# A change to a kernel

A Trainium2 kernel in raw Bass. Each change is traced through the code before it is run; then its result is given, and at the end why.

## The inputs

From the reference program:

~~~python
D_MODEL = 1024
BATCH = 1
SEQ = 1024
DEPTH = 1
GRID_W = 64
CTX_LEN = 256
D_SSD = D_MODEL
SSD_HEADDIM = 64
SSD_HEADS = D_SSD // SSD_HEADDIM
SSD_GROUPS = 4
SSD_HEADS_PER_GROUP = SSD_HEADS // SSD_GROUPS
SSD_STATE = 128
CONV_W = 5
CHUNK = 128
CONV_DIM = D_SSD + 2 * SSD_GROUPS * SSD_STATE
D_FOURIER = D_MODEL // 2
FOURIER_GROUPS = 4
FOURIER_CH = D_FOURIER // FOURIER_GROUPS
D_MIX = D_SSD + D_FOURIER
D_PROJ = D_SSD + CONV_DIM + 2 * SSD_HEADS + D_FOURIER
N_EXPERT_GROUPS = 4
EXPERTS_PER_GROUP = 8
N_EXPERTS = N_EXPERT_GROUPS * EXPERTS_PER_GROUP
TOP_K_INNER = 2
D_EXPERT = D_MODEL // 2
EXPERT_BLOCK = 128
EPS = 1e-6
SSM_WIDTH = D_MODEL // 2
SSM_GROUP_CH = 16
SSM_GROUPS = SSM_WIDTH // SSM_GROUP_CH
SSM_STATE = 64
SGU_WIDTH = D_MODEL // 2
SGU_HEADS = 8
SGU_HEAD_DIM = SGU_WIDTH // SGU_HEADS
SGU_CHUNK = 128
IN_WIDTH = SSM_WIDTH + 2 * SGU_WIDTH
N_GROUPS = 4
N_EXPERTS_2 = N_GROUPS * EXPERTS_PER_GROUP
TOP_K = 2
D_FF_EXPERT = D_MODEL // 2
def setup_inputs(seed=0):
    out = dict(first_inputs(seed))
    for name, value in second_inputs(seed + 1).items():
        if name != "x":
            out[name + "_2"] = value
    return out
def setup_inputs(seed=0):
    import zlib
    import numpy as np
    out = dict(_drawn_inputs(seed))
    spreads = {}
    factors = {}
    for name, (base, spread) in spreads.items():
        noise = np.random.default_rng([zlib.crc32(name.encode()), seed]).standard_normal(out[name].shape)
        drawn = base * np.exp(spread * noise) if base else spread * noise
        out[name] = jnp.asarray(drawn.astype(out[name].dtype))
    for name, factor in factors.items():
        out[name] = (out[name] * factor).astype(out[name].dtype)
    return out
~~~

## The kernel

This version passes the check below. Parts that the changes do not touch are left out, as marked.

~~~python
import math
from contextlib import ExitStack
import concourse.bass as bass
from concourse import mybir
P = 128
D = 1024
SEQ = 1024
T = SEQ // P
J = D // P
N_EXPERTS = 32
SB = 64
PAIR = P + SB
# ... lines 13 to 32 left out
def moe_phase(nc, tag, x_in, mod, norm_w, w_rg, b_rg, w_re, b_re, w_gate, w_up, w_down, yrows, pool_dma, keep):
    xr_dram = nc.dram_tensor(f"{tag}_xr", (SEQ, D), F32, kind="Internal").ap()
    blk_dram = nc.dram_tensor(f"{tag}_blk", (1, 4 * NPAIR), I32, kind="Internal").ap()
    x_t = x_in.rearrange("(t p) d -> t p d", p=P)
# ... lines 37 to 39 left out
    NF = w_gate.shape[2]
# ... lines 41 to 43 left out
    with ExitStack() as ctx:
        def sb(name, shape, dt=F32):
            return ctx.enter_context(nc.sbuf_tensor(f"{tag}_{name}", shape, dt))
        def sem(name):
            return ctx.enter_context(nc.semaphore(f"{tag}_{name}"))
# ... lines 49 to 68 left out
        with ExitStack() as c2:
# ... lines 70 to 103 left out
            sg = sb2("sg", [P, T])
# ... lines 105 to 159 left out
            s_st = sem("st")
# ... lines 161 to 477 left out
def mixed_moe(nc, tag, mix, mod, norm_w, w_rg, b_rg, w_re, b_re, w_gate, w_up, w_down, final_w, x_out, yrows, pool_dma):
    xr_dram = nc.dram_tensor(f"{tag}_xr", (SEQ, D), F32, kind="Internal").ap()
    blk_dram = nc.dram_tensor(f"{tag}_blk", (1, 4 * NPAIR), I32, kind="Internal").ap()
    out_t = x_out.rearrange("(t p) d -> t p d", p=P)
# ... lines 482 to 484 left out
    NF = w_gate.shape[2]
# ... lines 486 to 488 left out
    with ExitStack() as ctx:
        def sb(name, shape, dt=F32):
            return ctx.enter_context(nc.sbuf_tensor(f"{tag}_{name}", shape, dt))
        def sem(name):
            return ctx.enter_context(nc.semaphore(f"{tag}_{name}"))
        X = sb("X", [P, T, D])
# ... lines 495 to 516 left out
        with ExitStack() as c2:
# ... lines 518 to 526 left out
            sg, de, e2, den, posf = (sb2(n, [P, T]) for n in ("sg", "de", "e2", "den", "posf"))
# ... lines 528 to 562 left out
            s_mm, s_y, s_sq, s_var, s_rstd, s_sqrt, s_xm, s_xs = (sem(k) for k in ("mm", "y", "sq", "var", "rstd", "sqrt", "xm", "xs"))
# ... lines 564 to 568 left out
            mix_load, mix_residual, mix_high, mix_low, mix_first, mix_tile, mix_evict, K, shares = programs(
# ... lines 570 to 899 left out
def mixed_output(nc, m_dram, w_v, x_rows, gate):
    K, R = D // P, 4
    def alloc(to, tag):
        wh, wl = (to.enter_context(nc.sbuf_tensor(f"{tag}_{n}", [P, K, D], F32R)) for n in ("wh", "wl"))
        mh, ml = (to.enter_context(nc.sbuf_tensor(f"{tag}_{n}", [P, K, SEQ], F32R)) for n in ("mh", "ml"))
        grow = to.enter_context(nc.sbuf_tensor(f"{tag}_grow", [P, D], F32))
        return (wh, wl, mh, ml, grow), 4 * (2 * K * D + 2 * K * SEQ + D)
    def programs(nc, tag, ctx, sem, mixed, ring, X, acc, s_mm, s_y, s_x):
        wh, wl, mh, ml, grow = mixed
        s_raw = [sem(f"raw{r}") for r in range(R)]
        s_hi, s_lo, s_g, s_t = (sem(k) for k in ("hi", "lo", "sg", "st2"))
        units = []
# ... lines 912 to 932 left out
        def step(t, k):
            x_h, x_l = mh[:, k, t * P:(t + 1) * P], ml[:, k, t * P:(t + 1) * P]
            for c in range(2):
                o, cs = acc[:, t % 2, c * 512:(c + 1) * 512], slice(c * 512, (c + 1) * 512)
# ... lines 937 to 963 left out
def moe_tail(nc, tag, sem, X, x_a, ident, ss, rstd, gate1, gate2, pos1, pos2, yrows, s_ga, final_w, out_t):
    NF = D // 2
    with ExitStack() as c2:
# ... lines 967 to 974 left out
        acc = c2.enter_context(nc.psum_tensor(f"{tag}_cacc", [P, 4, D], F32))
        s_mm = sem("cmm")
        s_row = sem("row")
        s_a = sem("a")
        s_sd = sem("sd")
        s_cm = sem("cm")
        s_q = sem("q")
        s_k = sem("k")
# ... lines 983 to 1050 left out
def expert_pairs(nc, tag, w_a, w_b, s_wa, s_wb, wide, idx_w, piece_b, NE, NF, xr_dram, xr_half, blk_dram, yrows, ident, s_xb, sem, idx_a, idx_b, x_a, x_b, g2):
# ... lines 1052 to 1055 left out
    with ExitStack() as ctx:
        def sb(name, shape, dt=F32):
            return ctx.enter_context(nc.sbuf_tensor(f"{tag}_{name}", shape, dt))
# ... lines 1059 to 1076 left out
        s_used = sem("used")
# ... lines 1078 to 1082 left out
        s_wh, s_wl, s_ring, s_xTh, s_hTl = (sem(k) for k in ("wh", "wl", "ring", "xTh", "hTl"))
# ... lines 1084 to 1087 left out
        with nc.Block() as block:
# ... lines 1089 to 1136 left out
            def _(pe):
# ... lines 1138 to 1151 left out
                def up_a(i, out, u):
                    for h in range(2):
                        w_h, w_l = (w[:, h, :].rearrange("p (j f) -> p j f", f=NF) for w in (ring_h, ring_l))
# ... lines 1155 to 1173 left out
                def down_a(i, h):
                    w_h, w_l = (w[:, h, :].rearrange("p (c d) -> p c d", d=D) for w in (ring_h, ring_l))
# ... lines 1176 to 1325 left out
        self.engine, self.semaphore, self.n = engine, semaphore, 0
# ... lines 1327 to 1331 left out
def mod_phase(nc, rows, w, b, out):
    G3 = out.shape[1] // 512 // NQ4
    n_r = len(rows)
    R = 6
    with ExitStack() as ctx:
        cs = ctx.enter_context(nc.sbuf_tensor("mod_c", [P, n_r, J], F32))
        sg = ctx.enter_context(nc.sbuf_tensor("mod_s", [P, n_r, J], F32))
        row = ctx.enter_context(nc.sbuf_tensor("mod_r", [P, G3, 512], F32))
        ring = ctx.enter_context(nc.sbuf_tensor("mod_ring", [P, R, NQ4, 512], F32))
        acc = ctx.enter_context(nc.psum_tensor("mod_acc", [P, G3, 512], F32))
        s_w = [ctx.enter_context(nc.semaphore(f"mod_w{r}")) for r in range(R)]
        s_c, s_b, s_silu, s_mm, s_row, s_out = (ctx.enter_context(nc.semaphore(f"mod_{k}"))
# ... lines 1344 to 1385 left out
def mod_tiles(nc, ctx, parts, acc):
    R = 5
# ... lines 1388 to 1390 left out
    cs = ctx.enter_context(nc.sbuf_tensor("mt_c", [P, len(parts), J], F32))
    sg = ctx.enter_context(nc.sbuf_tensor("mt_s", [P, len(parts), J], F32))
    row = ctx.enter_context(nc.sbuf_tensor("mt_row", [P, NG, 512], F32))
    ring = ctx.enter_context(nc.sbuf_tensor("mt_ring", [P, R, NQ4, 512], F32))
    s_w = [ctx.enter_context(nc.semaphore(f"mt_w{r}")) for r in range(R)]
    s_c, s_b, s_mm, s_row, s_out = (ctx.enter_context(nc.semaphore(f"mt_{k}"))
# ... lines 1397 to 1446 left out
def mod_chunks(nc, ctx, tag, part, cs, sg, ring, macc, row, one):
    src, w, b, out = part
    R, NA, MC = ring.shape[1], macc.shape[1], ring.shape[2]
    n_c, n = w.shape[1] // MC, MC // NQ4
    s_w = [ctx.enter_context(nc.semaphore(f"{tag}_w{r}")) for r in range(R)]
    s_c, s_b, s_f, s_sum, s_e, s_out = (ctx.enter_context(nc.semaphore(f"{tag}_{k}")) for k in ("c", "b", "f", "sum", "e", "out"))
# ... lines 1453 to 1499 left out
H, G, HD, NS, CW = 16, 4, 64, 128, 5
# ... lines 1501 to 1506 left out
def mixer1_in(nc, x_t, c_t, mod, norm1, w_v, conv_w, conv_b, ssd_norm, dt_bias, a_log, ident, masks, cwb, bT, cT,
# ... lines 1508 to 1529 left out
    with ExitStack() as ctx:
        def sb(name, shape, dt_=F32):
            return ctx.enter_context(nc.sbuf_tensor(f"xp_{name}", shape, dt_))
        def sem(name):
            return ctx.enter_context(nc.semaphore(f"xp_{name}"))
        xh, xl = sb("xh", [P, J, TT * P], F32R), sb("xl", [P, J, TT * P], F32R)
        raw = sb("raw", [P, 2, J, P])
        wh, wl = sb("wh", [P, 2, J, P], F32R), sb("wl", [P, 2, J, P], F32R)
# ... lines 1538 to 1555 left out
        with ExitStack() as conv_only:
            def cb(name, shape):
                return conv_only.enter_context(nc.sbuf_tensor(f"xp_{name}", shape, F32))
# ... lines 1559 to 1568 left out
        acc = ctx.enter_context(nc.psum_tensor("xp_acc", [P, 4, 512], F32))
        pt2 = pt[:, :, :].rearrange("p (r a) (b c) -> p r (a b) c", r=2, c=P)
        s_x = [sem(f"x{r}") for r in range(4)]
        s_raw = [sem(f"raw{r}") for r in range(2)]
# ... lines 1573 to 1576 left out
        s_sq, s_var, s_sd, s_rstd, s_xs, s_tr, s_nev, s_th, s_tl = (
            sem(k) for k in ("sq", "var", "sd", "rstd", "xs", "tr", "nev", "th", "tl"))
        s_hi, s_lo, s_mm, s_ev, s_pad, s_cv, s_ch, s_xc, s_tq, s_te, s_link = (
            sem(k) for k in ("hi", "lo", "mm", "ev", "pad", "cv", "ch", "xc", "tq", "te", "link"))
# ... lines 1581 to 1594 left out
        with nc.Block() as block:
# ... lines 1596 to 1607 left out
            def _(sp):
                def weights(n):
                    c0, nc_ = columns(n)
                    if n >= 2:
                        sp.wait_ge(s_lo, n - 1)
                    sp.dma_start(raw[:, n % 2, :, 0:nc_], w_v[:, :, c0:c0 + nc_]).then_inc(s_raw[n % 2], 16)
# ... lines 1614 to 1624 left out
                for t in range(TT):
                    if t >= 4:
                        sp.wait_ge(s_xs, t - 3)
                    sp.dma_start(xin[:, t % 4, :], x_t[t] if t < T else c_t[t - T]).then_inc(s_x[t % 4], 16)
                    if t == 0:
                        for k in range(2):
                            for c, src in enumerate((norm1, mod[k, D:2 * D], mod[k, 0:D])):
# ... lines 1632 to 1659 left out
            def _(pe):
# ... lines 1661 to 1669 left out
                def product(n, g):
                    i, (a, w), m = at[n, g], PARTS[g], columns(n)[1]
                    pe.wait_ge(s_lo, n + 1)
# ... lines 1673 to 1677 left out
                    for j in range(J):
                        h, l = wh[:, n % 2, j, 0:m], wl[:, n % 2, j, 0:m]
# ... lines 1680 to 1682 left out
                    last.then_inc(s_mm, 1)
# ... lines 1684 to 1750 left out
            def _(act):
                def high(n):
                    m = columns(n)[1]
                    act.wait_ge(s_raw[n % 2], 16 * (n // 2 + 1))
                    nc.scalar.activation(wh[:, n % 2, :, 0:m], raw[:, n % 2, :, 0:m], ACT.Copy).then_inc(s_hi, 1)
                def drain(n, g):
                    i, (a, w) = at[n, g], PARTS[g]
                    act.wait_ge(s_mm, i + 1)
                    if n < NM:
# ... lines 1760 to 1765 left out
                        nc.scalar.activation(xpad[:, n % 2, o:o + w], acc[:, i % 4, 0:w], ACT.Copy).then_inc(s_ev, 1)
                    elif n == DT:
                        nc.scalar.activation(dtT[:, a:a + w], acc[0:2 * H, i % 4, 0:w], ACT.Copy).then_inc(s_ev, 1)
                    else:
# ... lines 1770 to 1772 left out
                        nc.scalar.activation(ob[:, o % RO, :], acc[:, i % 4, :], ACT.Silu if n < F0 else ACT.Copy).then_inc(s_ev, 1)
                        act.wait_ge(s_ev, i + 1)
                        d = z_dram[:, n - Z0, a:a + w] if n < F0 else f_dram[:, n - F0, a:a + w]
# ... lines 1776 to 1799 left out
                for t in range(TT + 3):
# ... lines 1801 to 1805 left out
                    if 0 < t <= TT:
# ... lines 1807 to 1810 left out
                        nc.scalar.activation(xs[:, v % 2, :], xin[:, v % 4, :], ACT.Copy, scale=rstd[:, v:v + 1]).then_inc(s_xs, 1)
                    if t < TT:
                        act.wait_ge(s_var, t + 1)
                        nc.scalar.activation(rstd[:, t:t + 1], ss[:, t:t + 1], ACT.Sqrt).then_inc(s_sd, 1)
                    if t in (2, 3):
                        high(t - 2)
                    if t > 2:
                        act.wait_ge(s_nev, t - 2)
                        nc.scalar.activation(xh[:, :, (t - 3) * P:(t - 2) * P], tv[:, (t - 3) % 2, :, :], ACT.Copy).then_inc(s_th, 1)
# ... lines 1820 to 1835 left out
            def _(v):
                def low(n):
                    m = columns(n)[1]
                    v.wait_ge(s_hi, n + 1)
                    nc.vector.tensor_tensor(wl[:, n % 2, :, 0:m], raw[:, n % 2, :, 0:m], wh[:, n % 2, :, 0:m].bitcast(F32),
                                            ALU.subtract).then_inc(s_lo, 1)
# ... lines 1842 to 1921 left out
                for t in range(TT + 3):
                    if t < TT:
                        v.wait_ge(s_sq, t + 1)
                        nc.vector.tensor_scalar(ss[:, t:t + 1], ss[:, t:t + 1], 1.0 / D, EPS, ALU.mult, ALU.add).then_inc(s_var, 1)
                        v.wait_ge(s_sd, t + 1)
# ... lines 1927 to 1962 left out
def ssd_scan(nc, masks, ident, xs_dram, b_dram, bT, cT, eend, etot, acs, lnd, a_dram, d_skip, z_dram, y_dram, ssq):
# ... lines 1964 to 1975 left out
    R = 3
    with ExitStack() as ctx:
        def sb(name, shape):
            return ctx.enter_context(nc.sbuf_tensor(f"ss_{name}", shape, F32))
        def ps(name, shape):
            return ctx.enter_context(nc.psum_tensor(f"ss_{name}", shape, F32))
        def sem(name):
            return ctx.enter_context(nc.semaphore(f"ss_{name}"))
        w = sb("w", [P, R, H, P])
        xr, br = sb("xr", [P, R, D]), sb("br", [P, R, G * NS])
# ... lines 1986 to 1992 left out
        cbm = sb("cbm", [P, G, P])
# ... lines 1994 to 1996 left out
        p_cb = ps("cb", [P, G, P])
# ... lines 1998 to 2005 left out
        s_in, s_b, s_r, s_e, s_ea, s_sq, s_xe, s_h, s_cbm, s_gm, s_yo, s_y, s_cb, s_o, s_st, s_dg, s_q, s_v, s_qe = (
            sem(k) for k in ("in", "b", "r", "e", "ea", "sq", "xe", "h", "cbm", "gm", "yo", "y", "cb", "o", "st", "dg", "q", "v", "qe"))
# ... lines 2008 to 2010 left out
        with nc.Block() as block:
            @block.sync
            def _(sp):
# ... lines 2014 to 2027 left out
                def gated_out(k):
                    n = nth[k]
                    sp.wait_ge(s_y, k + 1)
                    sp.dma_start(y_dram[:, :, tok(k)], yz[:, n % 2, :, :]).then_inc(s_yd[n % 2], 16)
# ... lines 2032 to 2059 left out
            def _(pe):
                def states(i):
# ... lines 2062 to 2064 left out
                    for g in range(G):
# ... lines 2066 to 2068 left out
                def products(k):
                    if k >= 1:
                        pe.wait_ge(s_cbm, k)
                    for g in range(G):
# ... lines 2073 to 2083 left out
                def within(k):
# ... lines 2085 to 2087 left out
                    if k >= 1:
                        pe.wait_ge(s_y, k)
# ... lines 2090 to 2121 left out
            def _(act):
# ... lines 2123 to 2130 left out
                def states_products(k):
# ... lines 2132 to 2134 left out
                    nc.scalar.activation(cbm[:, :, :], p_cb[:, :, :], ACT.Copy).then_inc(s_cbm, 1)
                def keep(k):
                    act.wait_ge(s_dg, k + 1)
                    nc.scalar.activation(ysb[:, jobs[lat[k]][1], :, :], p_y[:, :, :], ACT.Copy).then_inc(s_y, 1)
                def square(k):
                    n = nth[k]
                    act.wait_ge(s_y, k + 1)
# ... lines 2142 to 2156 left out
            def _(v):
# ... lines 2158 to 2176 left out
                def within(k):
                    v.wait_ge(s_cbm, k + 1)
                    v.wait_ge(s_e, k + 1)
                    x = w[:, k % R, :, :].rearrange("p (g r) l -> p g r l", g=G)
                    nc.vector.tensor_tensor(x, x, bc(cbm[:, :, :], HG, 2), ALU.mult).then_inc(s_gm, 1)
                def mean_square(n):
                    v.wait_ge(s_q, n + 1)
                    nc.vector.tensor_scalar(ssq[:, tok(close[n])], p_q[:, :], 1.0 / D, EPS, ALU.mult, ALU.add).then_inc(s_qe, 1)
# ... lines 2185 to 2201 left out
                for k in range(NK):
# ... lines 2203 to 2215 left out
                    if k in nth:
                        v.wait_ge(s_dg, k + 1)
                        n = nth[k]
                        v.wait_ge(s_z[n % 2], 16 * (n // 2 + 1))
                        if n >= 2:
                            v.wait_ge(s_yd[n % 2], 16 * (n // 2))
                            v.wait_ge(s_sq, n - 1)
                        link(nc.vector.tensor_tensor(ysb[:, c, :, :], p_y[:, :, :], ysb[:, c, :, :], ALU.add))
                        nc.vector.tensor_tensor(yz[:, n % 2, :, :], ysb[:, c, :, :], zb[:, n % 2, :, :], ALU.mult).then_inc(s_y, 1)
                    if k + 2 < NK:
# ... lines 2226 to 2232 stand in the diff
        def sb(name, shape):
            return ctx.enter_context(nc.sbuf_tensor(f"fo_{name}", shape, F32))
        def ps(name, shape):
            return ctx.enter_context(nc.psum_tensor(f"fo_{name}", shape, F32))
# ... lines 2237 to 2243 stand in the diff
        cw = sb("cw", [P, G, 2, P])
        ab = sb("ab", [P, 2, T, C])
        bb = sb("bb", [P, 2, T, C])
        p_u = ps("u", [P, 2, T // 2, 2, P])
        p_f = ps("f", [P, 2, T, P])
        p_m = p_u[:, 0, :, :, :].rearrange("p (a t) c n -> p a (t c n)", a=2)
        mod_clear, mod_load, mod_store, mod_silu, mod_products, mod_finish, n_mod = mod_tiles(nc, ctx, mod_parts, p_m)
        p_w = p_f[:, 0, :, :].rearrange("p (g a) c -> p g a c", a=2)
        s_in, s_rt, s_w, s_cw, s_u, s_ev, s_v, s_g, s_o, s_oe, s_ol = (
            sem(k) for k in ("in", "rt", "w", "cw", "u", "ev", "v", "g", "o", "oe", "ol"))
        s_f = [sem(f"f{g}") for g in range(G)]
        with nc.Block() as block:
# ... lines 2256 to 2262 stand in the diff
                sp.dma_start(wf[:, :, :], w_four.rearrange("g c d -> c g d")).then_inc(s_in, 16)
                for g in range(G):
# ... lines 2265 to 2270 stand in the diff
                pe.wait_ge(s_in, 32)
                for g in range(G):
                    for a in range(2):
                        last = nc.tensor.matmul(p_w[:, g, a, :], tab[:, a, :], wf[:, g, :], start=True, stop=True)
                last.then_inc(s_w, 1)
                pe.wait_ge(s_cw, 1)
                for g in range(G):
                    pe.wait_ge(s_f[g], 16)
                    for h in range(2):
                        u = 2 * g + h
                        if u >= 2:
                            pe.wait_ge(s_ev, 2 * (u - 1))
                        for i in range(T // 2):
                            t = h * (T // 2) + i
                            last = nc.tensor.matmul(p_u[:, u % 2, i, :, :], fT[:, g, t * P:(t + 1) * P], cw[:, g, :, :],
                                                    start=True, stop=True)
                        last.then_inc(s_u, 1)
                pe.wait_ge(s_ev, 4 * G - 2)
                mod_products(pe, 0, J)
                pe.wait_ge(s_rt, 16)
                for g in range(G):
                    pe.wait_ge(s_g, g * NB // G + 1)
# ... lines 2293 to 2301 left out
                    if g == 2:
                        mod_products(pe, 2 * J, 2 * J + 4)
                mod_products(pe, 2 * J + 4, n_mod)
            @block.scalar
            def _(act):
                mod_silu(act)
                for u in range(2 * G):
                    g, t = u // 2, slice(u % 2 * (T // 2), (u % 2 + 1) * (T // 2))
                    act.wait_ge(s_u, u + 1)
                    nc.scalar.activation(ab[:, 0, t, g * P:(g + 1) * P], p_u[:, u % 2, :, 0, :], ACT.Copy).then_inc(s_ev, 1)
                    nc.scalar.activation(ab[:, 1, t, g * P:(g + 1) * P], p_u[:, u % 2, :, 1, :], ACT.Copy, scale=-1.0).then_inc(s_ev, 1)
# ... lines 2313 to 2318 stand in the diff
                v.wait_ge(s_w, 1)
                nc.vector.tensor_copy(cw[:, :, :, :], p_w[:, :, :, :]).then_inc(s_cw, 1)
                re, im = 0, 1
                RT = 0.5 ** 0.5
                def tt(o, a, b, op):
                    return nc.vector.tensor_tensor(o, a, b, op)
                def butterflies(n):
                    v.wait_ge(s_ev, 4 * G // NB * (n + 1))
                    x, y = (z[:, :, :, n * CB:(n + 1) * CB] for z in (ab, bb))
                    for c in (re, im):
                        tt(y[:, c, 0:4, :], x[:, c, 0:4, :], x[:, c, 4:8, :], ALU.add)
# ... lines 2330 to 2348 left out
                        tt(y[:, c, 2:4, :], x[:, c, 2:8:4, :], x[:, o, 3:8:4, :], op[0])
                        last = tt(y[:, c, 6:8, :], x[:, c, 2:8:4, :], x[:, o, 3:8:4, :], op[1])
                    last.then_inc(s_g, 1)
                butterflies(0)
                mod_finish(v, 0)
                butterflies(1)
                for g in range(G):
                    if g == 2:
                        mod_finish(v, 1)
                    v.wait_ge(s_oe, g + 1)
# ... lines 2359 to 2364 stand in the diff
    s_hi, s_lo = (ctx.enter_context(nc.semaphore(f"{tag}_{k}")) for k in ("hi", "lo"))
    def value(u):
        v, shape = raw[u % R], units[u][1].shape
        return v if len(shape) == 2 else v.rearrange("p (a b) -> p a b", b=shape[2])
    def sync(sp):
        for u, (src, _, _) in enumerate(units):
            if u >= R:
                sp.wait_ge(s_lo, u - R + 1)
            sp.dma_start(value(u), src).then_inc(s_raw[u % R], 16)
    def scalar(act):
        for u, (_, high, _) in enumerate(units):
            act.wait_ge(s_raw[u % R], 16 * (u // R + 1))
            nc.scalar.activation(high, value(u), ACT.Copy).then_inc(s_hi, 1)
    def vector(v):
        for u, (_, high, low) in enumerate(units):
# ... lines 2380 to 2386 stand in the diff
    with ExitStack() as ctx:
        def sb(name, shape, dt_=F32):
# ... lines 2389 to 2404 stand in the diff
            if k < KY:
                units.append(("y", k, 0))
        units += [("y", k, 1) for k in range(KY)]
        at = {u: i for i, u in enumerate(units)}
# ... lines 2409 to 2427 stand in the diff
                for t in range(T):
                    if t >= RX:
                        sp.wait_ge(s_o[t % RX], 16 * (t // RX))
                    sp.dma_start(xb[t % RX][:, :], x_rows(t)).then_inc(s_x[t % RX], 16)
            @block.tensor
            def _(pe):
                def step(t, k):
                    if k < KY:
                        tok = slice(t % TH * P, (t % TH + 1) * P)
# ... lines 2437 to 2448 stand in the diff
                    for t in range(TH):
                        last = step(t, k)
                    last.then_inc(s_k, 1)
                for t in range(TH, T):
                    pe.wait_ge(s_y, t - TH + 1)
                    for k in korder:
                        if t == TH and k < KY:
                            pe.wait_ge(s_lo, 1 + at["y", k, 1])
                        last = step(t, k)
# ... lines 2458 to 2465 stand in the diff
                        if k < KY:
                            nc.scalar.activation(high, v, ACT.Copy, scale=ncol[:, k:k + 1]).then_inc(s_hi, 1)
                        else:
                            nc.scalar.activation(high, v, ACT.Copy).then_inc(s_hi, 1)
                    else:
                        if h == 1:
                            act.wait_ge(s_k, KF + k + 1)
                        act.wait_ge(s_sc, h * KY + k + 1)
                        nc.scalar.activation(high, v, ACT.Copy).then_inc(s_hi, 1)
                for t in range(T):
                    act.wait_ge(s_y, t + 1)
                    act.dma_start(out_rows(t), xb[t % RX][:, :]).then_inc(s_o[t % RX], 16)
# ... lines 2478 to 2480 left out
            def _(v):
                link = Chain(v, s_t)
                def scaled(u):
                    what, k, h = units[u]
                    if what == "y":
                        v.wait_ge(s_raw[u % R], 16 * (u // R + 1))
                        r = raw[u % R][:, 0:512]
                        nc.vector.tensor_tensor(r, r, ssq[:, h * 512:(h + 1) * 512], ALU.mult).then_inc(s_sc, 1)
                def inverse(h):
                    if h == 0:
                        v.wait_ge(s_sd, 1)
                    r = ssq[:, h * 512:(h + 1) * 512]
# ... lines 2493 to 2504 stand in the diff
                        nc.vector.scalar_tensor_tensor(out=low, in0=source(u)[1], scalar=ncol[:, k:k + 1], in1=high.bitcast(F32),
                                                       op0=ALU.mult, op1=ALU.subtract).then_inc(s_lo, 1)
                    else:
                        nc.vector.tensor_tensor(low, source(u)[1], high.bitcast(F32), ALU.subtract).then_inc(s_lo, 1)
                v.wait_ge(s_g, 16)
                for t in range(T):
                    if t < TH:
                        v.wait_ge(s_k, K)
                    else:
                        v.wait_ge(s_mm, t - TH + 1)
# ... lines 2515 to 2517 left out
                    nc.vector.tensor_tensor(xb[t % RX][:, :], o, xb[t % RX][:, :], ALU.add).then_inc(s_y, 1)
def mixer1_phase(nc, x, ctx_in, mod, norm1, w_in, conv_w, conv_b, dt_bias, a_log, d_skip, ssd_norm, w_four, w_out,
                 dft, rot, yrows, x1_out, mod_part, four_parts):
    x_t, c_t, out_t = (a.rearrange("(t p) d -> t p d", p=P) for a in (x, ctx_in, x1_out))
    w_v = w_in.rearrange("(p j) n -> p j n", j=J)
    xs_dram = nc.dram_tensor("x1_xs", (TT, P, D), F32, kind="Internal").ap()
    b_dram = nc.dram_tensor("x1_bt", (TT, P, G * NS), F32, kind="Internal").ap()
    z_dram = nc.dram_tensor("x1_zd", (P, J, SEQ), F32, kind="Internal").ap()
    y_dram = nc.dram_tensor("x1_yd", (P, J, SEQ), F32, kind="Internal").ap()
    a_dram = nc.dram_tensor("x1_ad", (2, T, H, P), F32, kind="Internal").ap()
    f_dram = nc.dram_tensor("x1_fd", (P, G, SEQ), F32, kind="Internal").ap()
    with ExitStack() as top:
# ... lines 2530 to 2535 stand in the diff
            masks = tuple(sb(n, [P, P]) for n in ("mLE", "mGT", "mGE", "mLT", "mONE"))
            bT, cT = sb("bT", [P, G, SEQ]), sb("cT", [P, G, SEQ])
            eend, etot, acs, lnd = (sb(n, [P, TT, 2 * H]) for n in ("eend", "etot", "acs", "lnd"))
            mixer1_in(nc, x_t, c_t, mod, norm1, w_v, conv_w, conv_b, ssd_norm, dt_bias, a_log, ident, masks, cwb, bT, cT,
# ... lines 2540 to 2548 stand in the diff
            @block.sync
            def _(sp):
                sp.dma_start(dst, src).then_inc(s_st, 16)
                sp.wait_ge(s_st, 16)
def dft_tables():
    import numpy as np
    c = np.arange(P)
    a = 2 * np.pi * np.outer(c, c) / P
    scale = 1.0 / np.sqrt(SEQ * P)
    dft = np.stack([np.cos(a), np.sin(a)], 1) * scale
    k = (np.arange(T)[:, None] + T * np.arange(P)[None, :])
    b = 2 * np.pi * np.mod(c[:, None, None] * k, SEQ) / SEQ
    rot = np.stack([np.cos(b), np.sin(b)], 1)
    return dft.astype(np.float32), rot.astype(np.float32)
SG, SN, SC = 32, 64, 16
NQ = SG // 2
TC = P // SC
# ... lines 2566 to 2574 left out
def branch_ahead(nc, ctx, area, X, yb_dram, w_b):
    flat = area[:, :, :, :].rearrange("p a j s -> p (a j s)")
    U = M2 * 512
    w_h, w_l = (flat[:, k * U:(k + 1) * U].rearrange("p (m n) -> p m n", m=M2) for k in range(2))
    y_h, y_l = (flat[:, k * U:(k + 2) * U].rearrange("p (m s) -> p m s", m=M2) for k in (2, 4))
    raw = [X[:, 2 * r:2 * r + 2, :].rearrange("p a d -> p (a d)").rearrange("p (m n) -> p m n", m=M2) for r in range(2)]
    s_raw = [ctx.enter_context(nc.semaphore(f"ah_raw{r}")) for r in range(2)]
    s_hi, s_lo = (ctx.enter_context(nc.semaphore(f"ah_{k}")) for k in ("hi", "lo"))
    units = [(w_b.rearrange("(m p) n -> p m n", p=P)[:, :, 0:512], w_h, w_l)]
    units += [(yb_dram[:, :, t], y_h[:, :, t], y_l[:, :, t]) for t in (slice(0, 512), slice(512, SEQ))]
    def load(sp, u):
        if u >= 2:
            sp.wait_ge(s_lo, u - 1)
        sp.dma_start(raw[u % 2], units[u][0]).then_inc(s_raw[u % 2], 16)
    def high(act, u):
        act.wait_ge(s_raw[u % 2], 16 * (u // 2 + 1))
        nc.scalar.activation(units[u][1], raw[u % 2], ACT.Copy).then_inc(s_hi, 1)
    def low(v, u):
        v.wait_ge(s_hi, u + 1)
        nc.vector.tensor_tensor(units[u][2], raw[u % 2], units[u][1].bitcast(F32), ALU.subtract).then_inc(s_lo, 1)
    return (w_h, w_l), (y_h, y_l), load, high, low, s_lo
def merge(nc, ya_dram, gates, w_a, w_b, m_dram, ahead, X):
    with ExitStack() as ctx:
        wh, wl = (ctx.enter_context(nc.sbuf_tensor(f"mg_w{n}", [P, 3, M2, 512], F32R)) for n in "hl")
        yh, yl = (ctx.enter_context(nc.sbuf_tensor(f"mg_y{n}", [P, M2, SEQ], F32R)) for n in "hl")
        s_ah = ahead[5]
        gs = ctx.enter_context(nc.sbuf_tensor("mg_gs", [P, 4, 2, 512], F32))
        acc = ctx.enter_context(nc.psum_tensor("mg_acc", [P, 4, 2, 512], F32))
        s_g = [ctx.enter_context(nc.semaphore(f"mg_g{r}")) for r in range(4)]
        s_o = [ctx.enter_context(nc.semaphore(f"mg_o{r}")) for r in range(4)]
        s_mm, s_v, s_m = (ctx.enter_context(nc.semaphore(f"mg_{k}")) for k in ("mm", "v", "m"))
        steps = [(m, h) for m in range(D // P) for h in range(2)]
        w_v = [w.rearrange("(m p) n -> p m n", p=P) for w in (w_a, w_b)]
        raw = [X[:, 2 * r:2 * r + 2, :].rearrange("p a d -> p (a d)") for r in range(3)]
        assert 2 * D == M2 * 512
        place = {(0, 0): 0, (1, 0): 1, (1, 1): 2}
        def w_parts(n, k):
            if (n, k) == (0, 1):
                return ahead[0]
            return wh[:, place[n, k], :, :], wl[:, place[n, k], :, :]
        def y_parts(k):
            return ahead[1] if k else (yh, yl)
        def w_unit(n, k):
            return (w_v[k][:, :, n * 512:(n + 1) * 512], *w_parts(n, k))
# ... lines 2619 to 2621 left out
        units = [w_unit(0, 0), y_unit(0), y_unit(1), w_unit(1, 0), w_unit(1, 1)]
# ... lines 2623 to 2625 left out
        split_sync, split_scalar, split_vector, s_lo = split_stream(nc, ctx, "mgs", units, raw)
        with nc.Block() as block:
            @block.sync
            def _(sp):
                split_sync(sp)
                for i, (m, h) in enumerate(steps):
                    if i >= 4:
                        sp.wait_ge(s_o[i % 4], 16 * (i // 4))
                    for k in range(2):
                        sp.dma_start(gs[:, i % 4, k, :], gates[k][m][:, h * 512:(h + 1) * 512]).then_inc(s_g[i % 4], 16)
            @block.tensor
            def _(pe):
                for t, (i, k) in enumerate(turns):
# ... lines 2639 to 2644 left out
                    if (i, k) in needed:
                        pe.wait_ge(s_lo, needed[i, k])
                    o = acc[:, i % 4, k, :]
                    (w_h, w_l), (y_h, y_l) = w_parts(n, k), y_parts(k)
                    for j in range(M2):
                        nc.tensor.matmul(o, w_h[:, j, c], y_h[:, j, tok], start=(j == 0), stop=False)
                        nc.tensor.matmul(o, w_h[:, j, c], y_l[:, j, tok], start=False, stop=False)
                        last = nc.tensor.matmul(o, w_l[:, j, c], y_h[:, j, tok], start=False, stop=(j == M2 - 1))
                    if t == final[i]:
                        last.then_inc(s_mm, 1)
            @block.vector
            def _(v):
                split_vector(v)
                link = Chain(v, s_v)
                for i, (m, h) in enumerate(steps):
                    v.wait_ge(s_mm, i + 1)
                    v.wait_ge(s_g[i % 4], 32 * (i // 4 + 1))
# ... lines 2662 to 2671 left out
def load(nc, tag, dst, src):
    with nc.semaphore(f"{tag}_s") as s_ld:
# ... lines 2674 to 2678 left out
def mixer2_front(nc, h_t, mod, norm1, w_in, w_gate, b_gate, a_re, a_im, b_re, b_im, c_re, c_im, d_skip, log_step,
                 w_glu, b_glu, ln_g, ln_b, sgu_w, sgu_b, combine, yrows, final_w, ya_dram, yb_dram, gates, area, ahead):
    X, ident, gate1, gate2, ss1, rstd1, pos1, pos2, s_ga = combine
    NF = D // 2
# ... lines 2683 to 2689 left out
    y_dram = nc.dram_tensor("x2_yd", (W2, TC, P), F32, kind="Internal").ap()
# ... lines 2691 to 2704 left out
    with ExitStack() as ctx:
        def sb(name, shape, dt_=F32, to=ctx):
            return to.enter_context(nc.sbuf_tensor(f"xq_{name}", shape, dt_))
        def sem(name):
            return ctx.enter_context(nc.semaphore(f"xq_{name}"))
        xh, xl = area[:, 0], area[:, 1]
        ahead_load, ahead_high, ahead_low = ahead[2:5]
        raw = sb("raw", [P, 2, J, P])
        wh, wl = sb("wh", [P, 2, J, P], F32R), sb("wl", [P, 2, J, P], F32R)
# ... lines 2714 to 2722 left out
        acc = ctx.enter_context(nc.psum_tensor("xq_acc", [P, 4, 512], F32))
        pt = ctx.enter_context(nc.psum_tensor("xq_pt", [P, 4, 512], F32))
        s_raw = [sem(f"raw{r}") for r in range(2)]
        s_o = [sem(f"o{r}") for r in range(RO)]
        s_hi, s_lo, s_mm, s_ev, s_ya = (sem(k) for k in ("hi", "lo", "mm", "ev", "ya"))
# ... lines 2728 to 2731 left out
        def weights(sp, n):
            if n >= 2:
                sp.wait_ge(s_lo, n - 1)
            sp.dma_start(raw[:, n % 2, 0:rows_of(n), :], source(n)).then_inc(s_raw[n % 2], 16)
        def high(act, n):
            act.wait_ge(s_raw[n % 2], 16 * (n // 2 + 1))
            k = rows_of(n)
            nc.scalar.activation(wh[:, n % 2, 0:k, :], raw[:, n % 2, 0:k, :], ACT.Copy).then_inc(s_hi, 1)
        def low(pool, n):
            pool.wait_ge(s_hi, n + 1)
            k = rows_of(n)
            nc.gpsimd.tensor_tensor(wl[:, n % 2, 0:k, :], raw[:, n % 2, 0:k, :], wh[:, n % 2, 0:k, :].bitcast(F32),
                                    ALU.subtract).then_inc(s_lo, 1)
        def product(pe, n, g, x_h, x_l):
            i, tok, k = at[n, g], slice(g * 512, (g + 1) * 512), rows_of(n)
            pe.wait_ge(s_lo, n + 1)
# ... lines 2748 to 2750 left out
            for j in range(k):
                nc.tensor.matmul(o, wh[:, n % 2, j, :], x_h[:, j, tok], start=(j == 0), stop=False)
                nc.tensor.matmul(o, wh[:, n % 2, j, :], x_l[:, j, tok], start=False, stop=False)
                last = nc.tensor.matmul(o, wl[:, n % 2, j, :], x_h[:, j, tok], start=False, stop=(j == k - 1))
            last.then_inc(s_mm, 1)
        def gate(act, n, g):
            i, o, m = at[n, g], 2 * (n - G0) + g, n - G0
            act.wait_ge(s_mm, i + 1)
# ... lines 2759 to 2763 left out
        with ExitStack() as st:
            def sa(name, shape, dt_=F32):
                return sb(name, shape, dt_, st)
# ... lines 2767 to 2784 left out
            stat, ag, sd = sa("stat", [P, T, 6]), sa("ag", [P, T, 2]), sa("sd", [P, T])
# ... lines 2786 to 2791 left out
            v_ = {n: sa(n, [P, NQ]) for n in ("lr", "dtv", "m", "th", "k", "r", "ra", "sn", "cs", "den", "nr", "t1", "t2", "fr", "fi")}
            t_mm, t_row, t_a, t_cm, t_f, t_q, t_k, t_sd, t_r, t_out = (
                sem(f"cm_{k}") for k in ("mm", "row", "a", "cm", "f", "q", "k", "sd", "r", "out"))
# ... lines 2795 to 2797 left out
            s_sq, s_var, s_sd, s_rstd, s_xs, s_tr, s_nev, s_th, s_tl = (
                sem(k) for k in ("sq", "var", "sd", "rstd", "xs", "tr", "nev", "th", "tl"))
# ... lines 2800 to 2814 left out
            with nc.Block() as block:
# ... lines 2816 to 2835 left out
                def _(sp):
# ... lines 2837 to 2841 left out
                    for c, src in enumerate((norm1, mod[D:2 * D], mod[0:D])):
# ... lines 2843 to 2961 left out
                def _(act):
                    def drain(n, g):
                        i = at[n, g]
                        if n >= G0:
                            gate(act, n, g)
                            return
                        act.wait_ge(s_mm, i + 1)
# ... lines 2969 to 2972 left out
                        else:
# ... lines 2974 to 2976 left out
                            nc.scalar.activation(zob[:, m % 2, :, g * 64:(g + 1) * 64], acc[:, i % 4, :].rearrange("p (c t) -> p t c", t=TC),
                                                 ACT.Copy).then_inc(s_ev, 1)
# ... lines 2979 to 2981 left out
                    def mixing(t):
                        for k, g in enumerate((gate1, gate2)):
                            nc.scalar.activation(dg[:, t % 2, k, :], ident[:, :], ACT.Copy, scale=g[:, t:t + 1]).then_inc(t_a, 1)
                    mixing(0)
                    mixing(1)
                    for t in range(T + 2):
# ... lines 2988 to 2994 left out
                        if 1 <= t <= T:
                            u = t - 1
                            act.wait_ge(s_var, u + 1)
                            nc.scalar.activation(rstd[:, u:u + 1], ss[:, u:u + 1], ACT.Sqrt).then_inc(s_sd, 1)
# ... lines 2999 to 3001 left out
                            nc.scalar.activation(xs[:, u % 2, :], X[:, u, :], ACT.Copy, scale=rstd[:, u:u + 1]).then_inc(s_xs, 1)
                        if t < T:
                            act.wait_ge(t_k, t + 1)
                            nc.scalar.activation(rstd1[:, t:t + 1], ss1[:, t:t + 1], ACT.Sqrt).then_inc(t_sd, 1)
                        if t >= 2:
                            act.wait_ge(s_nev, t - 1)
                            nc.scalar.activation(xh[:, :, (t - 2) * P:(t - 1) * P], tv[:, (t - 2) % 2, :, :], ACT.Copy).then_inc(s_th, 1)
# ... lines 3009 to 3015 left out
                    for i, (n, g) in enumerate(order[0:done[NB - 1]]):
                        drain(n, g)
                        if done[n] == i + 1:
                            high(act, n + 2)
                            if n == 0:
# ... lines 3021 to 3026 left out
                                nc.scalar.activation(v_["cs"][:, :], v_["ra"][:, :], ACT.Sin).then_inc(s_ca, 1)
                            if n == A0 - 1:
                                act.wait_ge(s_cd, 1)
                                for t in range(T):
                                    act.wait_ge(s_pt, Q_V + t + 1)
                                    nc.scalar.activation(vv[:, t, :], slot(Q_V + t), ACT.Copy).then_inc(s_ta, 1)
                            if n == A0:
                                act.wait_ge(s_ag, 1)
                                nc.scalar.activation(sd[:, :], sd[:, :], ACT.Sqrt).then_inc(s_lsd, 1)
# ... lines 3036 to 3038 left out
                def _(v):
# ... lines 3040 to 3056 left out
                    def discretized():
# ... lines 3058 to 3077 left out
                        tt(P_re[:, 1, :], g("m"), g("cs"), ALU.mult)
# ... lines 3079 to 3082 left out
                        link(nc.vector.tensor_copy(phase8[0], g("cs")))
# ... lines 3084 to 3127 left out
                    def normalized():
# ... lines 3129 to 3134 left out
                        nc.vector.tensor_scalar(sd[:, :], ag[:, :, 1], LN_EPS, None, ALU.add).then_inc(s_ag, 1)
                        v.wait_ge(s_lsd, 1)
                        ln(nc.vector.reciprocal(sd[:, :], sd[:, :]))
                        v.wait_ge(s_l, 32)
                        for t in range(T):
                            ln(nc.vector.tensor_scalar(vv[:, t, :], vv[:, t, :], ag[:, t, 0:1], sd[:, t:t + 1], ALU.subtract, ALU.mult))
# ... lines 3141 to 3164 left out
                    for t in range(T + 3):
# ... lines 3166 to 3179 left out
                        if 1 <= t <= T:
                            v.wait_ge(s_sd, t)
# ... lines 3182 to 3205 left out
        with ExitStack() as st:
            def sa(name, shape, dt_=F32):
                return sb(name, shape, dt_, st)
# ... lines 3209 to 3225 left out
            s_u = sem("u")
# ... lines 3227 to 3246 left out
            with nc.Block() as block:
# ... lines 3248 to 3402 left out
                def _(v):
# ... lines 3404 to 3410 left out
                    cs, sn = hre, him
# ... lines 3412 to 3514 left out
def free_semaphores(nc):
    used = list(nc.released_uncleared_semaphores)
# ... lines 3517 to 3548 left out
def kernel(**inputs):
# ... lines 3550 to 3555 left out
    dft, rot = dft_tables()
# ... lines 3557 to 3564 left out
~~~

## The check

Each version is built for the chip and then run in the instruction-level simulator with its race detector on. The run must end, and the outputs must be finite and agree with the reference within bounds. A version can fail by a data race, a semaphore race, a deadlock, NaN or inf, wrong values, a read of memory that it has not written, or a refusal by the build. The simulator fills memory that was never written with NaN and refuses most reads of bytes that still belong to an earlier tile. The race detector takes semaphore waits and drains, with what follows from them, as order. Queue order serves between TensorE's matmuls and transposes, except in the row-tile case below; on another engine it does not order a compute instruction's write after an earlier compute instruction's read, whatever the distance. It also counts as data races, when nothing orders them, two engines on one PSUM bank and 32-partition quadrant, reads included; two matmuls from different row tiles of one tiling mode into one bank and quadrant; and two Pool instructions in which different Q7 cores both read or both write the same 16 partitions, the cores being counted from each operand's start partition. A wait on an engine's compute instruction covers its earlier compute instructions. Most reads of SBUF or PSUM bytes last written under another tensor's name are refused, padding included.

## Change 1, to the kernel above

~~~diff
--- before.py
+++ after.py
@@ -2226,7 +2226,7 @@
                         causal(k + 2)
                 for n in (T - 2, T - 1):
                     mean_square(n)
-def fourier(nc, f_dram, fh, fl, w_four, dft, rot, mod_parts):
+def fourier(nc, f_dram, fh, fl, w_four, dft, rot, mod_parts, w_f, wf_raw, wf_h, wf_l, s_wf):
     C, NB = G * P, 2
     CB = C // NB
     with ExitStack() as ctx:
@@ -2237,7 +2237,7 @@
         def sem(name):
             return ctx.enter_context(nc.semaphore(f"fo_{name}"))
         used = list(nc.released_uncleared_semaphores)
-        fT = sb("fT", [P, G, SEQ])
+        fT = wf_raw
         tab = sb("tab", [P, 2, P])
         rt = sb("rt", [P, 2, T, P])
         wf = sb("wf", [P, G, P])
@@ -2256,7 +2256,13 @@
             @block.gpsimd
             def _(pool):
                 mod_clear(pool)
-                pool.sem_clear(range(min(used), max(used) + 1))
+                a = min(used)
+                while a <= max(used):
+                    b = a
+                    while b + 1 in used:
+                        b += 1
+                    pool.sem_clear(range(a, b + 1))
+                    a = min([n for n in used if n > b], default=max(used) + 1)
             @block.sync
             def _(sp):
                 sp.dma_start(tab[:, :, :], dft).then_inc(s_in, 16)
@@ -2265,6 +2271,9 @@
                     sp.dma_start(fT[:, g, :], f_dram[:, g, :]).then_inc(s_f[g], 16)
                 sp.dma_start(rt[:, :, :, :], rot).then_inc(s_rt, 16)
                 mod_load(sp)
+                sp.wait_ge(s_u, 2 * G)
+                for g in range(G):
+                    sp.dma_start(fT[:, g, :], w_f[:, g, :]).then_inc(s_wf[0][g], 16)
                 mod_store(sp)
             @block.tensor
             def _(pe):
@@ -2313,6 +2322,9 @@
                 for g in range(G):
                     act.wait_ge(s_o, g + 1)
                     nc.scalar.activation(fh[:, g, :].rearrange("p (n k) -> p k n", k=T), p_f[:, g % 2, :, :], ACT.Copy).then_inc(s_oe, 1)
+                for g in range(2):
+                    act.wait_ge(s_wf[0][g], 16)
+                    nc.scalar.activation(wf_h[:, g, :], wf_raw[:, g, :], ACT.Copy).then_inc(s_wf[1], 1)
             @block.vector
             def _(v):
                 link = Chain(v, s_v)
@@ -2359,6 +2371,9 @@
                     o = [z[:, g, :].rearrange("p (n k) -> p k n", k=T) for z in (fl, fh)]
                     nc.vector.tensor_tensor(o[0], p_f[:, g % 2, :, :], o[1].bitcast(F32), ALU.subtract).then_inc(s_ol, 1)
                 mod_finish(v, 2)
+                for g in range(2):
+                    v.wait_ge(s_wf[1], g + 1)
+                    nc.vector.tensor_tensor(wf_l[:, g, :], wf_raw[:, g, :], wf_h[:, g, :].bitcast(F32), ALU.subtract).then_inc(s_wf[2], 1)
 def split_stream(nc, ctx, tag, units, raw):
     R = len(raw)
     s_raw = [ctx.enter_context(nc.semaphore(f"{tag}_raw{r}")) for r in range(R)]
@@ -2380,7 +2395,7 @@
             v.wait_ge(s_hi, u + 1)
             nc.vector.tensor_tensor(low, value(u), high.bitcast(F32), ALU.subtract).then_inc(s_lo, 1)
     return sync, scalar, vector, s_lo
-def mixer1_out(nc, tag, fh, fl, y_dram, ssq, ncol, w_y, w_f, x_rows, gate, out_rows):
+def mixer1_out(nc, tag, fh, fl, y_dram, ssq, ncol, w_y, wf, x_rows, gate, out_rows):
     KY, KF, R, TH, RX = J, G, 4, T // 2, 3
     K = KY + KF
     korder = list(range(KY, K)) + list(range(KY))
@@ -2389,16 +2404,21 @@
             return ctx.enter_context(nc.sbuf_tensor(f"{tag}_{name}", shape, dt_))
         def sem(name):
             return ctx.enter_context(nc.semaphore(f"{tag}_{name}"))
-        wh, wl = sb("wh", [P, K, D], F32R), sb("wl", [P, K, D], F32R)
+        wf_raw, wf_h, wf_l, (s_raw, s_hi, s_lo) = wf
+        wh, wl = sb("wh", [P, K - 2, D], F32R), sb("wl", [P, K - 2, D], F32R)
         yh, yl = sb("yh", [P, KY, SEQ // 2], F32R), sb("yl", [P, KY, SEQ // 2], F32R)
         grow = sb("grow", [P, D])
-        raw = [sb(f"raw{r}", [P, D]) for r in range(R)]
+        raw = [wf_raw[:, r, :] for r in range(R)]
         xb = [sb(f"xb{r}", [P, D]) for r in range(RX)]
+        def w_parts(k):
+            if KY <= k < KY + 2:
+                return wf_h[:, k - KY, :], wf_l[:, k - KY, :]
+            n = k if k < KY else k - 2
+            return wh[:, n, :], wl[:, n, :]
         acc = ctx.enter_context(nc.psum_tensor(f"{tag}_acc", [P, TH, D], F32))
-        s_raw = [sem(f"raw{r}") for r in range(R)]
         s_x, s_o = [sem(f"sx{r}") for r in range(RX)], [sem(f"so{r}") for r in range(RX)]
-        s_g, s_sd, s_rs, s_sc, s_hi, s_lo, s_k, s_mm, s_t, s_y = (
-            sem(k) for k in ("sg", "sd", "rs", "sc", "hi", "lo", "k", "mm", "st", "sy"))
+        s_g, s_sd, s_rs, s_sc, s_k, s_mm, s_t, s_y = (sem(k) for k in ("sg", "sd", "rs", "sc", "k", "mm", "st", "sy"))
+        assert R == KF == G
         units = []
         for k in korder:
             units.append(("w", k, 0))
@@ -2409,19 +2429,18 @@
         def source(u):
             what, k, h = units[u]
             if what == "w":
-                return (w_y[:, k, :] if k < KY else w_f[:, k - KY, :]), raw[u % R][:, :]
+                return w_y[:, k, :] if k < KY else None, raw[u % R][:, :]
             return y_dram[:, k, h * 512:(h + 1) * 512], raw[u % R][:, 0:512]
         def split(u):
             what, k, h = units[u]
             if what == "w":
-                return wh[:, k, :], wl[:, k, :]
+                return w_parts(k)
             return yh[:, k, :], yl[:, k, :]
         with nc.Block() as block:
             @block.sync
             def _(sp):
-                for u in range(len(units)):
-                    if u >= R:
-                        sp.wait_ge(s_lo, u - R + 1)
+                for u in range(R, len(units)):
+                    sp.wait_ge(s_lo, u - R + 1)
                     sp.dma_start(source(u)[1], source(u)[0]).then_inc(s_raw[u % R], 16)
                     if u == R:
                         sp.dma_start(grow[:, :], gate.partition_broadcast(P)).then_inc(s_g, 16)
@@ -2437,12 +2456,13 @@
                         x_h, x_l = yh[:, k, tok], yl[:, k, tok]
                     else:
                         x_h, x_l = fh[:, k - KY, t * P:(t + 1) * P], fl[:, k - KY, t * P:(t + 1) * P]
+                    w_h, w_l = w_parts(k)
                     for c in range(2):
                         cs = slice(c * 512, (c + 1) * 512)
                         o = acc[:, t % TH, cs]
-                        nc.tensor.matmul(o, x_h, wh[:, k, cs], start=(k == korder[0]), stop=False)
-                        nc.tensor.matmul(o, x_h, wl[:, k, cs], start=False, stop=False)
-                        last = nc.tensor.matmul(o, x_l, wh[:, k, cs], start=False, stop=(k == korder[-1]))
+                        nc.tensor.matmul(o, x_h, w_h[:, cs], start=(k == korder[0]), stop=False)
+                        nc.tensor.matmul(o, x_h, w_l[:, cs], start=False, stop=False)
+                        last = nc.tensor.matmul(o, x_l, w_h[:, cs], start=False, stop=(k == korder[-1]))
                     return last
                 for k in korder:
                     pe.wait_ge(s_lo, 1 + (at["y", k, 0] if k < KY else at["w", k, 0]))
@@ -2458,8 +2478,11 @@
                     last.then_inc(s_mm, 1)
             @block.scalar
             def _(act):
-                nc.scalar.activation(ssq[:, :], ssq[:, :], ACT.Sqrt).then_inc(s_sd, 1)
                 for u, (what, k, h) in enumerate(units):
+                    if u == R:
+                        nc.scalar.activation(ssq[:, :], ssq[:, :], ACT.Sqrt).then_inc(s_sd, 1)
+                    if u < 2:
+                        continue
                     high, v = split(u)[0], source(u)[1]
                     if what == "w":
                         act.wait_ge(s_raw[u % R], 16 * (u // R + 1))
@@ -2493,12 +2516,14 @@
                     nc.vector.reciprocal(r, r).then_inc(s_rs, 1)
                     v.wait_ge(s_rs, h + 1)
                 for u, (what, k, h) in enumerate(units):
-                    if u == KF - 1:
+                    if u == KF:
                         inverse(0)
                     if u == KF + KY:
                         inverse(1)
                     if u + 1 < len(units):
                         scaled(u + 1)
+                    if u < 2:
+                        continue
                     high, low = split(u)
                     v.wait_ge(s_hi, u + 1)
                     if what == "w" and k < KY:
@@ -2530,6 +2555,8 @@
         ident = top.enter_context(nc.sbuf_tensor("x1_ident", [P, P], F32))
         ssq = top.enter_context(nc.sbuf_tensor("x1_ssq", [P, SEQ], F32))
         cwb = top.enter_context(nc.sbuf_tensor("x1_cwb", [P, (CW + 1) * 16 + J], F32))
+        s_wf = [[top.enter_context(nc.semaphore(f"x1_wraw{r}")) for r in range(G)]]
+        s_wf += [top.enter_context(nc.semaphore(f"x1_w{k}")) for k in ("hi", "lo")]
         with ExitStack() as mid:
             def sb(name, shape):
                 return mid.enter_context(nc.sbuf_tensor(f"x1_{name}", shape, F32))
@@ -2540,9 +2567,12 @@
                       eend, etot, acs, lnd, xs_dram, b_dram, z_dram, f_dram, a_dram, yrows, mod_part)
             ssd_scan(nc, masks, ident, xs_dram, b_dram, bT, cT, eend, etot, acs, lnd, a_dram, d_skip, z_dram, y_dram, ssq)
         fh, fl = (top.enter_context(nc.sbuf_tensor(f"x1_{n}", [P, G, SEQ], F32R)) for n in ("fh", "fl"))
-        fourier(nc, f_dram, fh, fl, w_four, dft, rot, four_parts)
+        wf_raw = top.enter_context(nc.sbuf_tensor("x1_fT", [P, G, SEQ], F32))
+        wf_h, wf_l = (top.enter_context(nc.sbuf_tensor(f"x1_{n}", [P, 2, D], F32R)) for n in ("wfh", "wfl"))
+        w_f = w_out[D:D + G * P, :].rearrange("(g p) n -> p g n", p=P)
+        fourier(nc, f_dram, fh, fl, w_four, dft, rot, four_parts, w_f, wf_raw, wf_h, wf_l, s_wf)
         mixer1_out(nc, "x1o", fh, fl, y_dram, ssq, cwb[:, (CW + 1) * 16:], w_out[0:D, :].rearrange("(m p) n -> p m n", p=P),
-                   w_out[D:D + G * P, :].rearrange("(g p) n -> p g n", p=P), lambda t: x_t[t], mod[0, 2 * D:3 * D], lambda t: out_t[t])
+                   (wf_raw, wf_h, wf_l, s_wf), lambda t: x_t[t], mod[0, 2 * D:3 * D], lambda t: out_t[t])
 def store(nc, tag, src, dst):
     with nc.semaphore(f"{tag}_s") as s_st:
         with nc.Block() as block:
~~~

### Trace

1. Hunks in order.
   - `fourier` gains `w_f, wf_raw, wf_h, wf_l, s_wf`, and `fT` becomes `wf_raw`.
   - Pool's `sem_clear` is cut into runs of `used`.
   - SP waits `s_u` at 8 after `mod_load`, then loads four `w_f` slices into `fT`.
   - ACT and DVE split slices 0 and 1 into `wf_h`, `wf_l`.
   - `mixer1_out` takes the tuple `wf`. `wh, wl` shrink to K-2 slots, `raw` becomes slices of `wf_raw`, and `s_raw, s_hi, s_lo` come from outside.
   - `source`, `split`, the SP loop, `step`, the place of the Sqrt, the skips of u < 2 and the place of `inverse(0)` change.
   - `mixer1_phase` allocates six semaphores and three tensors in `top`.

2. Shapes. `fT` was [P, G, SEQ], and `wf_raw` is the same shape in F32. `w_f[:, g, :]` is [P, D] with D = SEQ = 1024, so it fits `fT[:, g, :]`. `wf_h` and `wf_l` are [P, 2, D] F32R, written by ACT and by DVE. All operands are in SBUF and start at partition 0, so the DVE subtraction has both inputs in one quadrant.

3. Does the pool loop end, and which semaphores does it clear? Take `used` = {3,4,5,12,13}. First a=3 and b climbs to 5, clearing range(3,6). Next a = 12, b = 13, clearing range(12,14). Then the `min` of an empty list gives the default 14, and 14 <= 13 is false. Every member is cleared exactly once. `s_wf` is entered in `top`, which is still open, so its six are not released and cannot be in `used`; the old span could have covered them if they lay between `x1`'s neighbours. The clear therefore does not meet the DMA increments on `s_wf[0]`. `used` is read before the block's own semaphores `s_in` and so on are made, and these are taken while the released ones are still uncleared, as before.

4. Overwrite of `fT`. The old data is read by `nc.tensor.matmul(p_u[:, u % 2, i, :, :], fT[:, g, t * P:(t + 1) * P], ...)`, and `last.then_inc(s_u, 1)` runs for u = 0..7, giving 8. SP waits `s_u` at `2 * G` = 8. Matmuls complete in program order and a wait covers the earlier ones, so all reads are over. The first load of slice g was waited for by PE through `s_f[g]` at 16 before those matmuls, so the write-after-write is ordered too. Lines 2293 to 2301 are left out; they stand in the loop that follows `s_g`, and what they read is not printed, though the second stage needs `bb` and `rt`.

5. Can SP stall before the new loads and block ACT, DVE or PE? SP's `mod_load(sp)` needs ring slots freed by `mod_products`, the last of which is `mod_products(pe, 2 * J + 4, n_mod)`. PE reaches it after `s_g` and output slots that ACT and DVE drain. ACT's new waits come after all its `s_oe` increments, and DVE's new waits come after `s_ol` and `mod_finish(v, 2)`. No earlier PE, DVE or ACT step depends on the new ones. `s_u` reaches 8 before PE's first `mod_products`, so the wait is quickly met. `mod_store` is later on SP and nothing new waits for it. No cycle appears.

6. Split in `fourier`. ACT waits `s_wf[0][g]` at 16, copies into `wf_h[:, g, :]`, and `s_wf[1]` becomes 1, 2. DVE waits g+1 and subtracts; `s_wf[2]` becomes 1, 2. The full 16 is awaited, which the Trainium skill's DMA page gives as the point at which all data has landed. The DMA to `wf_raw` reaches DVE's read through ACT's wait.

7. Slices 2 and 3 may still be in flight at the block's end. Is the data awaited? In `mixer1_out` ACT at u = 2 does `act.wait_ge(s_raw[u % R], 16 * (u // R + 1))` = 16 on `s_wf[0][2]`, and likewise for u = 3. The tensor and semaphores live in `top`, so neither bytes nor counter are reused. Closed by that wait.

8. Units. `korder` = 8, 9, 10, 11, 0..7. u0..3 are w8..w11, u4 = w0, u5 = y0, u6 = w1, ..., u18 = w7, u19 = y7, and u20..27 are y at h = 1. `w_parts`: 8 and 9 go to `wf_h[0]`, `wf_h[1]`; 10 and 11 go to n = 8 and 9; 0..7 keep their index. `wh` has K-2 = 10 slots, so 9 is the last legal one and no two k share a slot.

9. SP. u=4 waits `s_lo` 1 and u=5 waits 2, both already met. Slots 0 and 1 were read by the high and low of units 0 and 1, whose DVE increments those are. u=6 waits 3, which is low(2) over slot 2. u=27 waits 24, low(23), slot 3. `s_raw[0]` reaches 32 with u=4 and ACT waits 16*(1+1) = 32. Slot 2 goes 16, then 32 at u=6, issued only after low(2), which followed ACT's wait on 16. One load per slot is in flight, so no increments mix. `source(u)[0]` is None only for k >= 8, and the SP loop starts at u=4.

10. Counters carried over. `s_hi` and `s_lo` enter at 2. ACT's u=2 makes `s_hi` 3, and DVE's `v.wait_ge(s_hi, u + 1)` asks 3. `s_lo` then becomes 3. PE waits 1, 2, 3, 4 for k = 8..11 and 1+5 = 6 for k = 0, matching increments in unit order. If the skipped units had been counted again, the waits would pass early; `continue` prevents that in both loops. The last unit gives 28 on each.

11. Sqrt and `inverse(0)`. ACT issues the Sqrt at u = 4, before its `s_raw[0]` wait of 32. DVE at u = 4 calls `inverse(0)`, waiting `s_sd` 1. Could this cross-lock? ACT needs only `s_raw` for u = 2 and 3, so it reaches the Sqrt without DVE. Then `scaled(5)` follows on DVE, reading `ssq` after `v.wait_ge(s_rs, h + 1)`, and increments `s_sc` to 1. ACT at u=5 waits 1; DVE issues `scaled(5)` before low(4), and low(4) waits only ACT's high(4). `scaled(5)` needs `s_raw[1]` = 32 from SP's u=5, freed by `s_lo` 2. All progress. For u = 0 and 1, `scaled` sees "w" units and does nothing. `inverse(1)` at u = 12 precedes `scaled(20)` at u = 19.

12. PE operands. `w_h[:, cs]` is [P, 512] F32R. The start is still k = 8 and the stop k = 7, and the bank groups are unchanged.

13. Space per partition. `mixer1_out` before: wh/wl 96 KiB, y 32, grow 4, raw 16, xb 12, fh/fl 32 = 192 KiB plus 5024 bytes of ident, ssq, cwb. After: 80 + 32 + 4 + 12 + 32 + 16 + 16 = 192 KiB plus the same 5024. Identical, so it fits. `fourier` after: fh/fl 32, fT 16, wfh/wfl 16, tab 1, rt 8, wf 2, cw 4, ab 32, bb 32 = 143 KiB, plus the mod ring. With NQ4 = 4 (left out, suggested by the quadrants) the ring is 5*4*512*4 = 40 KiB, giving 183. `mod_finish` runs for 0, 1, 2, suggesting NG = 3 and a row of 6 KiB, so 189 KiB plus small `cs` and `sg`. That is below the 192 KiB already held over the same outer base. NG and NQ4 stand in unseen lines.

14. Semaphore number. The six exist earlier than before, through `mixer1_in`, `ssd_scan` and `fourier`, where released ones are uncleared. The printed names there give roughly 120 or fewer against the 256 on the core in the Trainium skill's overview, of which some are reserved, but the complete total is not printed. All six are allocated before use and touched by no other printed phase.

15. Names. `raw` slices belong to the tensor `x1_fT`, written and read under that name in both phases. `wf_h` is written in full for both indices before PE reads it.

16. Weighing. No fault follows from the printed lines. The riskiest access is the SP load of `w_f` over `fT` with slices 2 and 3 outliving the block; `sp.wait_ge(s_u, 2 * G)` closes its front and ACT's `s_raw` wait of 16 closes its back. What remains is the unseen semaphore total and the `mod_tiles` sizes. The forecast is a pass.

Verdict before the run: it passes the check (chance of passing: 87 in 100).

### Result

The version passed the check. It also gave the right result on a Trainium2 chip.

## Why change 1 passed

A near version failed with a semaphore race:

~~~text
SemaphoreRace: SP (I-5700) increments semaphore 130:x1_wraw0 from 0 to 16 but is not ordered after Pool (I-5646), which cleared it: on hardware the increment may land before that and be discarded.
~~~

From that version to this one:

~~~diff
--- before.py
+++ after.py
@@ -2257,5 +2257,11 @@
             def _(pool):
                 mod_clear(pool)
-                pool.sem_clear(range(min(used), max(used) + 1))
+                a = min(used)
+                while a <= max(used):
+                    b = a
+                    while b + 1 in used:
+                        b += 1
+                    pool.sem_clear(range(a, b + 1))
+                    a = min([n for n in used if n > b], default=max(used) + 1)
             @block.sync
             def _(sp):
@@ -2473,6 +2479,7 @@
             @block.scalar
             def _(act):
-                nc.scalar.activation(ssq[:, :], ssq[:, :], ACT.Sqrt).then_inc(s_sd, 1)
                 for u, (what, k, h) in enumerate(units):
+                    if u == R:
+                        nc.scalar.activation(ssq[:, :], ssq[:, :], ACT.Sqrt).then_inc(s_sd, 1)
                     if u < 2:
                         continue
@@ -2510,5 +2517,5 @@
                     v.wait_ge(s_rs, h + 1)
                 for u, (what, k, h) in enumerate(units):
-                    if u == KF - 1:
+                    if u == KF:
                         inverse(0)
                     if u == KF + KY:
~~~

The weakest place is Pool's clear in `fourier`. This change makes the `s_wf` semaphores in `top`, before `mixer1_in` and `ssd_scan`, and keeps them live through `fourier`. Semaphores released by those phases, and likely by earlier ones, lie around them, so a single span from the lowest to the highest released number runs over them.

The near version kept `pool.sem_clear(range(min(used), max(used) + 1))`. Its message names `130:x1_wraw0`: Pool cleared it, and SP's `.then_inc(s_wf[0][g], 16)` raised it from 0 to 16 with nothing ordering the two. SP waits `s_u` at `2 * G` = 8, which PE raises; no printed line makes that wait follow Pool's clear. The rule, from the message, is that an increment unordered after a clear may be discarded.

Here `while b + 1 in used` stops each run at the first number that is not released. `pool.sem_clear(range(a, b + 1))` therefore touches members of `used` only, and a live `x1_wraw0` is not one. Before the change, `s_raw` was made inside `mixer1_out`, after `fourier`, so the wide span met no semaphore of this stream. The other two hunks between the versions move the Sqrt and `inverse(0)`; the message does not concern them.

The trace in hindsight. The forecast was right, and step 3 decided it: it walked the runs, noted that the old span could have covered `s_wf`, and closed that with membership of `used`. Step 16, however, ranks the `w_f` load over `fT` as the riskiest access and leaves out the clear, which is where the near version broke.

Step 13 infers NG and NQ4, whose values stand in unseen lines, and step 14 estimates its semaphore total; the message numbers `x1_wraw0` 130, which gives an index and no total. Step 4 leaves open what lines 2293 to 2301 read. The pass settles these three doubts for the build and the checker; the chip result was right too.

To carry over. When a change makes a semaphore outlive phases whose semaphores are released around it, check that every later range clear stops at the live numbers, or that its increments are ordered after the clear.
